# A change to a kernel

A Trainium2 kernel in Tile. Each change is traced through the code before it is run; then its result is given, and at the end why.

## The inputs

From the reference program:

~~~python
D_MODEL = 1024
BATCH = 1
SEQ = 512
DEPTH = 1
SSD_EXPAND = 2
SSD_D_INNER = SSD_EXPAND * D_MODEL
SSD_HEAD_DIM = 64
SSD_N_HEADS = SSD_D_INNER // SSD_HEAD_DIM
SSD_N_GROUPS = 4
SSD_D_STATE = 128
SSD_CONV = 4
SSD_CHUNK = 128
SSD_CONV_DIM = SSD_D_INNER + 2 * SSD_N_GROUPS * SSD_D_STATE
ATT_HEAD_DIM = 64
ATT_N_HEADS = D_MODEL // ATT_HEAD_DIM
ATT_N_KV = 4
ATT_WINDOW = 128
ATT_BLOCK = 128
ATT_SCALE = ATT_HEAD_DIM ** -0.5
ROPE_THETA = 500000.0
ROPE_DIM = ATT_HEAD_DIM // 4
MOE_N_GROUPS = 8
MOE_EXPERTS_PER_GROUP = 8
MOE_N_EXPERTS = MOE_N_GROUPS * MOE_EXPERTS_PER_GROUP
MOE_TOP_K = 2
MOE_D_FF = 256
MOE_BLOCK = 128
RMS_EPS = 1e-6
COL_Z = SSD_D_INNER
COL_XBC = SSD_CONV_DIM
COL_DT = SSD_N_HEADS
COL_Q = ATT_N_HEADS * ATT_HEAD_DIM
COL_K = ATT_N_KV * ATT_HEAD_DIM
COL_V = ATT_N_KV * ATT_HEAD_DIM
COL_GATE = D_MODEL
IN_COLS = COL_Z + COL_XBC + COL_DT + COL_Q + COL_K + COL_V + 2 * COL_GATE
DEPTH_2 = 2
N_META = 16
BLOCK_Q = 128
SB_HEADS = 16
EPS = 1e-6
def setup_inputs(seed=0):
    out = dict(first_inputs(seed))
    for name, value in second_inputs(seed + 1).items():
        if name != "x":
            out[name + "_2"] = value
    return out
def setup_inputs(seed=0):
    import zlib
    import numpy as np
    out = dict(_drawn_inputs(seed))
    spreads = {}
    factors = {'ssd_norm_g': 2.845,
     'q_norm_g': 8.0,
     'k_norm_g': 7.701,
     'sinks': 64.0,
     'b_router_group': 4.063,
     'b_router_expert': 4.328,
     'kv_norm_g_2': 2.823,
     'kv_k_norm_g_2': 6.59,
     'b_norm_g_2': 5.737,
     'b_q_norm_g_2': 5.703,
     'b_subln_g_2': 3.027}
    for name, (base, spread) in spreads.items():
        noise = np.random.default_rng([zlib.crc32(name.encode()), seed]).standard_normal(out[name].shape)
        drawn = base * np.exp(spread * noise) if base else spread * noise
        out[name] = __import__('jax').numpy.asarray(drawn.astype(out[name].dtype))
    for name, factor in factors.items():
        out[name] = (out[name] * factor).astype(out[name].dtype)
    return out
~~~

## The kernel

This version passes the check below. Parts that the changes do not touch are left out, as marked.

~~~python
import math
from contextlib import ExitStack
import numpy as np
import concourse.bass as bass
import concourse.tile as tile
from concourse import mybir
F32 = mybir.dt.float32
F32R = mybir.dt.float32r
BF16 = mybir.dt.bfloat16
I32 = mybir.dt.int32
AF = mybir.ActivationFunctionType
ALU = mybir.AluOpType
AX = mybir.AxisListType
ET = mybir.EngineType
PSUM = bass.MemoryType.PSUM
DRAM = bass.MemoryType.DRAM
# ... lines 17 to 49 left out
class K:
    def __init__(self, ctx, tc, I, O):
        self.ctx, self.tc, self.nc, self.I, self.O = ctx, tc, tc.nc, I, O
# ... lines 53 to 58 left out
        self.st = ctx.enter_context(tc.tile_pool(name="st", bufs=1))
# ... lines 60 to 74 left out
    NS, slot = 48, 516
    CAP, GE = 48, 5
# ... lines 77 to 100 left out
        raw = self.st.tile([128, 2112], F32, tag="raw", bufs=self.NRAW, name="raw")
# ... lines 102 to 105 left out
        raw = self.load(src, w) if raw is None else raw
# ... lines 107 to 110 left out
        h = self.st.tile([128, 2112], F32R, tag="wh", bufs=self.NSPL, name="wh")
# ... lines 112 to 154 left out
    def bc_row(self, src, w, name):
        t = self.cp.tile([128, w], F32, name=name)
        self.nc.gpsimd.dma_start(t, bass.AP(tensor=src.tensor, offset=src.offset, ap=[[0, 128], [1, w]]))
# ... lines 158 to 162 left out
    def weave(self, main, fills, per_step):
        due = 0.0
        for w in main:
            due = min(due, 4.0) + (per_step if per_step is not None else w)
            while due > 0 and fills:
                c = next(fills[0], None)
# ... lines 169 to 180 left out
    def block1_body(self):
        nc, tc, I = self.nc, self.tc, self.I
        sm = self.sm
        self.tc.keep_in_program_order(nc.scalar.preload_act_table_set("natural_log_exp_and_others"))
        xt = []
        for t in range(4):
            xt.append([self.S(name="xa")[:, :512] for _ in range(2)])
            for i in range(2):
                nc.sync.dma_start(xt[t][i], I["x"][t * 128:(t + 1) * 128, 512 * i:512 * (i + 1)])
# ... lines 190 to 196 left out
        ph = [self.P() if k < 6 else self.PD() for k in range(8)]
        for t in range(4):
            for i in range(2):
                j = self.S(name="junk")
                nc.scalar.activation(j[:, :512], xt[t][i], AF.Square, accum_out=s2[:, t, i:i + 1])
            nc.vector.tensor_tensor(ss[:, t:t + 1], s2[:, t, 0:1], s2[:, t, 1:2], op=ALU.add)
            self.rsqrt(r1[:, t:t + 1], ss[:, t:t + 1], 1.0 / D, 1)
            for i in range(2):
                nc.vector.tensor_scalar(xt[t][i], xt[t][i], r1[:, t:t + 1], None, op0=ALU.mult)
            for k in range(8):
                nc.tensor.transpose(ph[k][:, t * 128:(t + 1) * 128], xt[t][k // 4][:, (k % 4) * 128:(k % 4 + 1) * 128], self.ident)
        hh, hl = [], []
        for k in range(8):
            hh.append(self.X("hh"))
            hl.append(self.X("hl"))
            self.split_to(hh[k], hl[k], ph[k], g1[:, k:k + 1])
        del xt
# ... lines 214 to 286 left out
        for n in range(4):
# ... lines 288 to 291 left out
            for t in range(4):
# ... lines 293 to 297 left out
                if n == 3:
                    if t == 2:
                        lg = [self.logits(q, x2[2 * q:2 * q + 2], N) for q in range(2)]
                        next(lg[0])
                    n2 = self.norm2(t, x2[t], N)
                    next(n2)
                    if t == 3:
                        next(lg[1])
                    self.rest([n2])
        self.h2_split(N, 0, 4)
        next(lg[0])
        next(lg[1])
# ... lines 310 to 312 left out
    def norm2_prep(self):
        nc, sm, I = self.nc, self.sm, self.I
# ... lines 315 to 317 left out
        for i in range(2):
            src = I["norm2_g"]
            nc.sync.dma_start(N["g2"][i], bass.AP(tensor=src.tensor, offset=src.offset + 512 * i, ap=[[0, 128], [1, 512]]))
# ... lines 321 to 362 left out
        hT = []
# ... lines 364 to 396 left out
    def router(self):
        nc, pool, rt, CAP = self.nc, self.mt, self.rt, self.CAP
        lg = self.lg
        V = nc.vector
# ... lines 401 to 411 left out
        V.tensor_reduce(el, el4, axis=AX.X, op=ALU.add)
        v1, oh1, f1 = self.first_max(el, 8, "a")
        el2 = T([128, 4, 8], "el2")
        V.scalar_tensor_tensor(el2, oh1, NEG, el, op0=ALU.mult, op1=ALU.add)
        v2, oh2, f2 = self.first_max(el2, 8, "b")
        oh = T([128, 4, 8], "oh12")
        V.tensor_tensor(oh, oh1, oh2, op=ALU.add)
# ... lines 419 to 434 left out
        self.PV.tensor_tensor(e, gl, bc(gm, 8), op=ALU.subtract)
        self.PV.tensor_tensor(e2, v2, v1, op=ALU.subtract)
        nc.scalar.activation(e, e, AF.Exp)
        nc.scalar.activation(e2, e2, AF.Exp)
        self.pin(nc.scalar.preload_act_table_set("silu_and_others"))
        junk = T([128, 2, 4, 64], "jk")
        flat = lambda t: t.rearrange("p k t e -> p (k t) e")
        def pick(src, out):
            V.tensor_tensor(junk, OH, src, op=ALU.mult)
            V.tensor_reduce(out, flat(junk), axis=AX.X, op=ALU.add)
        row = lambda t: t.unsqueeze(1).unsqueeze(1).to_broadcast([128, 2, 4, 64])
        eid, rank, slot = T([128, 8], "eid"), K([128, 8], "rank"), T([128, 8], "slot")
        self.rank = [rank[:, 4 * k:4 * k + 4] for k in range(2)]
        V.tensor_scalar(fg, fg, 8.0 * CAP, 72.0 * CAP, op0=ALU.mult, op1=ALU.add)
        for k, f in enumerate((f1, f2)):
            V.scalar_tensor_tensor(eid[:, 4 * k:4 * k + 4], f, float(CAP), fg, op0=ALU.mult, op1=ALU.add)
        pick(pp[:, :256].rearrange("p (t e) -> p t e", t=4).unsqueeze(1).to_broadcast([128, 2, 4, 64]), rank)
        V.tensor_scalar(slot, rank, float(CAP), 8192.0, op0=ALU.is_ge, op1=ALU.mult)
        V.tensor_tensor(eid, eid, rank, op=ALU.add)
        V.tensor_tensor(slot, slot, eid, op=ALU.add)
        slots = K([128, 8, 16], "slots")
        self.slots = [slots[:, 4 * k:4 * k + 4] for k in range(2)]
        V.scalar_tensor_tensor(slots, self.iota[:, 0:16].unsqueeze(1).to_broadcast([128, 8, 16]), -float(CAP * self.GE), bc(slot, 16, 8), op0=ALU.mult, op1=ALU.add)
        yield
        V = self.PV
        cnt, sta, cum = K([128, 64], "cnt"), K([128, 64], "sta"), T([128, 64], "cum")
        self.cnt, self.sta = cnt, sta
        V.tensor_copy(cnt, pc[:, 0:64])
        V.tensor_tensor_scan(cum, self.ones[:, 0:64], cnt, 0.0, op0=ALU.mult, op1=ALU.add)
        V.tensor_tensor(sta, cum, cnt, op=ALU.subtract)
        sti = self.sti = K([1, 64], "sti", I32)
        V.tensor_copy(sti, sta[0:1])
        mxc = T([1, 1], "mxc")
        V.tensor_reduce(mxc, cnt[0:1], axis=AX.X, op=ALU.max)
        self.mxi = K([1, 1], "mxi", I32)
        V.tensor_copy(self.mxi, mxc)
        pg = T([128, 4], "pgr")
        V.tensor_reduce(pg, e, axis=AX.X, op=ALU.add)
        V.reciprocal(pg, pg)
        V.tensor_scalar(s, e2, 1.0, None, op0=ALU.add)
        V.reciprocal(s, s)
        gw = self.gw = [K([128, 4], "gw0"), K([128, 4], "gw1")]
        V.tensor_tensor(gw[0], s, pg, op=ALU.mult)
        V.tensor_tensor(gw[1], gw[0], e2, op=ALU.mult)
        ab = []
        for k in range(2):
            for t in range(4):
                A, B = [rt.tile([128, n], F32, tag="A" + x, bufs=8, name="A" + x) for x, n in (("a", CAP), ("b", 64))]
                V.tensor_scalar(A, self.iota[:, 0:CAP], self.rank[k][:, t:t + 1], None, op0=ALU.is_equal)
                V.tensor_scalar(B, OH[:, k, t], gw[k][:, t:t + 1], None, op0=ALU.mult)
                ab.append((A, B))
        yield
        pw = self.P()
        for i, (A, B) in enumerate(ab):
            self.pin(nc.tensor.matmul(pw[0:CAP, 0:64], lhsT=A, rhs=B, start=i == 0, stop=i == 7))
        self.wts = K([CAP, 64], "wts")
        V.tensor_copy(self.wts, pw[0:CAP, 0:64])
        yield
        junk = self.mp.tile([128, 512], F32, tag="lo", bufs=2, name="jk").rearrange("p (k t e) -> p k t e", k=2, t=4)
        pos = K([128, 8], "pos")
        self.pos = [pos[:, 4 * k:4 * k + 4] for k in range(2)]
        pick(row(sta), pos)
        V.tensor_tensor(pos, pos, rank, op=ALU.add)
    def moe(self):
        nc, tc, I, CAP = self.nc, self.tc, self.I, self.CAP
        V = nc.vector
        pool = tc.tile_pool
        with pool(name="mt", bufs=1) as self.mt, pool(name="mr", bufs=1) as self.mr, pool(name="mp", bufs=1) as self.mp, ExitStack() as ys:
            self.iota = self.mt.tile([128, 256], F32, name="iota")
            nc.sync.dma_start(self.iota, I["consts"][:, C_IOTA2:])
            self.moe_load(self.NRAW + self.NMP)
            rts = ExitStack()
            self.rt = rts.enter_context(pool(name="rt", bufs=1, side="right"))
            GE = self.GE
            NG = -(-64 // GE)
            self.xgs = [self.mp.tile([128, 8, GE, 64 + CAP], F32R, name=f"xg{i}") for i in range(2)]
            for xg in self.xgs:
                nc.gpsimd.memset(xg[:, :, :, CAP:64].bitcast(F32), 0.0)
            steps = self.router()
            next(steps)
# ... lines 515 to 525 stand in the diff
            for e in range(64):
                g, i = divmod(e, GE)
                A = (xg[:, :, i], W)
                p = self.PD()
                self.expert_m(A, p, 0)
                if e > 1:
                    h = self.expert_t(old)
                self.expert_m(A, p, 1)
                if e == 1:
                    h = self.expert_t(old)
                if e < 63:
                    W = self.expert_w(e + 1)
                if e == 0:
                    next(steps)
                    rts.close()
                    yS = self.yS = ys.enter_context(pool(name="yp", bufs=1)).tile([128, 8, 1088], F32, name="yS")
                    self.pin(nc.gpsimd.memset(yS, 0.0))
                if g < NG - 1:
                    next(x, None)
                sg = self.expert_l(e, p)
                if i == GE - 1:
                    xg = self.xgs[(g + 1) % 2]
                    if g < NG - 2:
                        x = self.group(g + 2)
                        next(x)
                if e == 2:
                    next(steps, None)
# ... lines 553 to 559 stand in the diff
                    self.xs.close()
                    self.hp = self.ctx.enter_context(pool(name="hp", bufs=1, side="right"))
                    hT = [self.hp.tile([128, T2], F32, tag="h", bufs=8, name="hT") for _ in range(8)]
                    PT = self.combine_begin(hT)
            self.expert_d(self.expert_t(old), 63)
            self.combine(hT, PT)
        return hT
# ... lines 567 to 573 stand in the diff
        yield
        V = nc.vector
        xg = self.xgs[g % 2]
        for k in range(0, 8, 2):
            p = self.P()
            for i in range(2):
                for t in range(4):
                    for j, x in enumerate(self.h2):
                        self.pin(nc.tensor.matmul(p[:, 256 * i:256 * i + 256], lhsT=x[2 * t + k // 4][:, (k % 4 + i) * 128:(k % 4 + i + 1) * 128], rhs=perm[:, t],
                                                  start=t == 0 and j == 0, stop=t == 3 and j == 1))
            p4 = p.rearrange("p (k c) -> p k c", k=2)[:, :, 0:CAP * GE].rearrange("p k (e c) -> p k e c", e=GE)
            nc.scalar.activation(xg[:, k:k + 2, :, 0:CAP], p4, AF.Copy)
            V.tensor_tensor(xg[:, k:k + 2, :, 64:64 + CAP], p4, xg[:, k:k + 2, :, 0:CAP].bitcast(F32), op=ALU.subtract)
            yield
    def combine_begin(self, hT):
        nc, I = self.nc, self.I
        V = nc.vector
        with self.tc.tile_pool(name="x2p", bufs=1, side="right") as xp:
            x2 = [self.moe_tile() for _ in range(2)]
            x2 = [x2[t // 2][:, t % 2 * 1024:t % 2 * 1024 + 1024] for t in range(4)]
            mt = xp.tile([16, 1024], F32, name="meta")
# ... lines 595 to 601 stand in the diff
                    A = xp.tile([128, 128], F32, tag="dg", bufs=2, name="dg")
                    V.tensor_scalar(A, self.ident, self.pos[k][:, t:t + 1], None, op0=ALU.mult)
                    nc.tensor.matmul(pr[:, 128 * t:128 * t + 128], lhsT=self.ones, rhs=A, start=True, stop=True)
                self.evac(prow[:, 512 * k:512 * k + 512], pr)
            for k in range(8):
                p = self.P()
                for t in range(4):
                    nc.tensor.transpose(p[:, t * 128:(t + 1) * 128], x2[t][:, k * 128:(k + 1) * 128], self.ident)
                nc.scalar.activation(hT[k][:, 16:528], p, AF.Copy)
            pm = self.P()
            for k in range(8):
                nc.tensor.transpose(pm[:, k * 16:(k + 1) * 16], mt[:, k * 128:(k + 1) * 128], self.ident[0:16, 0:16])
            for k in range(8):
                nc.scalar.activation(hT[k][:, 0:16], pm[:, k * 16:(k + 1) * 16], AF.Copy)
        NG = -(-64 // self.GE)
        PT = self.xgs[NG % 2].rearrange("p k a b -> p (k a b)")[:, 0:4096].rearrange("p (q c) -> p q c", q=8)
        for q in range(8):
            c = self.c[:, C_PIO + q:C_PIO + q + 1]
            V.tensor_scalar(PT[:, q], prow[:, 0:512], c, None, op0=ALU.is_equal)
            V.scalar_tensor_tensor(PT[:, q], prow[:, 512:1024], c, PT[:, q].bitcast(F32), op0=ALU.is_equal, op1=ALU.add)
        return PT
    def combine(self, hT, PT):
        nc = self.nc
        V = nc.vector
        with self.tc.tile_pool(name="cb", bufs=1, side="right") as cb:
            def turn(k):
                Y = [cb.tile([128, 1024], F32R, tag=x, bufs=2, name=x) for x in ("yh", "yl")]
                for h in range(2):
                    p = self.P()
                    for q in range(4):
                        a = 512 * h + 128 * q
                        nc.tensor.transpose(p[:, q * 128:(q + 1) * 128], self.yS[:, k, a:a + 128], self.ident)
                    hs = slice(512 * h, 512 * h + 512)
                    self.split_to(Y[0][:, hs], Y[1][:, hs], p)
                return Y
            def product(k, Y):
                p = self.PD()
                for q in range(8):
                    for i in range(2):
                        nc.tensor.matmul(p, lhsT=Y[i][:, q * 128:(q + 1) * 128], rhs=PT[:, q], start=q == 0 and i == 0, stop=q == 7 and i == 1)
                V.tensor_tensor(hT[k][:, 16:528], hT[k][:, 16:528], p, op=ALU.add)
            Y = turn(0)
            for k in range(8):
                Yn = turn(k + 1) if k < 7 else None
                product(k, Y)
                Y = Yn
    def overflow(self):
        nc, tc, I, CAP = self.nc, self.tc, self.I, self.CAP
        NB, NM = 1024 // CAP + 1, 511 // CAP + 1
        V = nc.vector
# ... lines 652 to 658 stand in the diff
        idx = self.c[:, C_IOTA:C_IOTA + 64]
        with tc.If(full > CAP):
            with tc.tile_pool(name="ov", bufs=1) as ov:
                T = lambda shape, name, dt=F32: ov.tile(shape, dt, name=name)
                nb, cum, B = T([128, 64], "nb"), T([128, 64], "ocum"), T([128, 64], "oB")
                V.memset(nb, 0.0)
                for m in range(1, NM):
                    V.scalar_tensor_tensor(nb, self.cnt, float(CAP * m), nb, op0=ALU.is_gt, op1=ALU.add)
                V.tensor_tensor_scan(cum, self.ones[:, 0:64], nb, 0.0, op0=ALU.mult, op1=ALU.add)
                V.tensor_tensor(B, cum, nb, op=ALU.subtract)
                pio = self.c[:, C_PIO:C_PIO + 1]
                m1, m2, m3 = T([128, 64], "om1"), T([128, 64], "om2"), T([128, 64], "om3")
                V.tensor_scalar(m1, B, pio, None, op0=ALU.is_le)
                V.scalar_tensor_tensor(m2, cum, pio, m1, op0=ALU.is_gt, op1=ALU.mult)
                eb = T([128, 128], "oeb")
                V.memset(eb, 0.0)
                V.tensor_tensor(m1, m2, idx, op=ALU.mult)
                V.tensor_reduce(eb[:, 0:1], m1, axis=AX.X, op=ALU.add)
                V.tensor_scalar(m3, B, -1.0, None, op0=ALU.mult)
                V.tensor_scalar(m3, m3, pio, 1.0, op0=ALU.add, op1=ALU.add)
                V.scalar_tensor_tensor(m3, m3, float(CAP), self.sta, op0=ALU.mult, op1=ALU.add)
                V.tensor_tensor(m1, m2, m3, op=ALU.mult)
                V.tensor_reduce(eb[:, 32:33], m1, axis=AX.X, op=ALU.add)
                nc.tensor.transpose(pa[:, 0:128], eb, self.ident)
                ebi, sbi, nbi = T([1, NB], "oebi", I32), T([1, NB], "osbi", I32), T([1, 1], "onbi", I32)
                V.tensor_copy(ebi, pa[0:1, 0:NB])
                V.tensor_copy(sbi, pa[32:33, 0:NB])
                V.tensor_copy(nbi, cum[0:1, 63:64])
                junk = T([128, 4, 64], "ojk")
                places = []
                for k in range(2):
                    m, bp, pp = T([128, 4], f"om{k}"), T([128, 4], f"obp{k}"), T([128, 4], f"opp{k}")
                    places.append((bp, pp))
                    V.tensor_scalar(m, self.rank[k], float(CAP), None, op0=ALU.is_ge)
                    for j in range(2, NM):
                        V.scalar_tensor_tensor(m, self.rank[k], float(CAP * j), m, op0=ALU.is_ge, op1=ALU.add)
                    V.tensor_tensor(junk, self.OH[k], B.unsqueeze(1).to_broadcast([128, 4, 64]), op=ALU.mult)
                    V.tensor_reduce(bp, junk, axis=AX.X, op=ALU.add)
                    V.scalar_tensor_tensor(bp, m, -1.0, bp, op0=ALU.add, op1=ALU.add)
                    V.scalar_tensor_tensor(pp, m, -float(CAP), self.rank[k], op0=ALU.mult, op1=ALU.add)
                    V.tensor_scalar(m, m, 0.0, 4096.0, op0=ALU.is_equal, op1=ALU.mult)
                    V.tensor_tensor(pp, pp, m, op=ALU.add)
                    for t in range(4):
                        A = ov.tile([128, CAP], F32, tag="oA", bufs=2, name="oA")
                        V.tensor_scalar(A, idx[:, 0:CAP], pp[:, t:t + 1], None, op0=ALU.is_equal)
                        Rt = ov.tile([128, NB], F32, tag="oR", bufs=2, name="oR")
                        V.tensor_scalar(Rt, idx[:, 0:NB], bp[:, t:t + 1], self.gw[k][:, t:t + 1], op0=ALU.is_equal, op1=ALU.mult)
                        nc.tensor.matmul(tab[0:CAP, 0:NB], lhsT=A, rhs=Rt, start=k == 0 and t == 0, stop=k == 1 and t == 3)
                wt = T([CAP, NB], "owt")
                V.tensor_copy(wt, tab[0:CAP, 0:NB])
                ci = T([128, 1], "oci")
                V.memset(ci, 0.0)
                n = nc.values_load(nbi[0:1, 0:1], min_val=0, max_val=NB, skip_runtime_bounds_check_because="1024 rows fill 1024 / CAP further blocks at most")
                with tc.For_i(0, n, 1) as i:
                    ex = nc.values_load(ebi[0:1, bass.ds(i, 1)], engines=[ET.SP], min_val=0, max_val=63,
                                        skip_runtime_bounds_check_because="an expert's number")
                    so = nc.values_load(sbi[0:1, bass.ds(i, 1)], engines=[ET.DVE], min_val=0, max_val=1024,
                                        skip_runtime_bounds_check_because="a place among 1024 rows")
                    wc = ov.tile([CAP, 1], F32, name="owc")
                    V.tensor_copy(wc, wt[:, bass.ds(i, 1)])
                    perm = [ov.tile([128, CAP], F32, tag="opm", bufs=4, name="opm") for _ in range(4)]
                    inb = [ov.tile([128, 4], F32, name=f"oin{k}") for k in range(2)]
                    for k, (bp, pp) in enumerate(places):
                        V.tensor_scalar(inb[k], bp, ci, None, op0=ALU.is_equal)
                        for t in range(4):
                            A = perm[t] if k == 0 else ov.tile([128, CAP], F32, tag="oA", bufs=2, name="oA")
                            V.tensor_scalar(A, idx[:, 0:CAP], pp[:, t:t + 1], inb[k][:, t:t + 1], op0=ALU.is_equal, op1=ALU.mult)
                            if k:
                                V.tensor_tensor(perm[t], perm[t], A, op=ALU.add)
                    V.tensor_scalar(ci, ci, 1.0, None, op0=ALU.add)
                    for k in range(8):
                        for t in range(4):
                            for x, h2 in enumerate(self.h2):
                                nc.tensor.matmul(po[:, k * CAP:(k + 1) * CAP], lhsT=h2[2 * t + k // 4][:, (k % 4) * 128:(k % 4 + 1) * 128].bitcast(F32), rhs=perm[t],
# ... lines 733 to 754 stand in the diff
            e, j = self.morder.pop(0)
            raw = self.moe_tile()
            self.pin(self.nc.sync.dma_start(raw, self.I["w_moe"][e, j]))
            self.mw[e, j] = raw
    def moe_tile(self):
        x = (self.mn - 2) % (self.NRAW + self.NMP)
        pool, b = (self.mr, self.NMP) if x < self.NMP and self.mn > 1 else (self.st, self.NRAW)
        self.mn += 1
        return pool.tile([128, 2112], F32, tag="raw", bufs=b, name="mraw")[:, :2048]
    def moe_raw(self, e, j):
        while (e, j) not in self.mw:
            self.moe_load(1)
        return self.mw.pop((e, j))
    def expert_w(self, e):
        nc = self.nc
        first = e == 0
        W = []
        for i in range(2):
            raw = self.moe_raw(e, i)
            h, l = [self.st.tile([128, 2112], F32R, tag=x, bufs=self.NSPL, name="m" + x)[:, :2048] for x in ("wh", "wl")]
            for k, c in enumerate((slice(0, 1024), slice(1024, 2048))):
                x = nc.scalar.activation(h[:, c], raw[:, c], AF.Copy)
                if first:
                    self.pin(x)
                eng = nc.gpsimd if first or e == 1 and i and k else self.PV if e == 2 else nc.vector
                eng.tensor_tensor(l[:, c], raw[:, c], h[:, c].bitcast(F32), op=ALU.subtract)
            W.append((h.rearrange("p (k c) -> p k c", k=8), l.rearrange("p (k c) -> p k c", k=8)))
        return W
    def expert_m(self, A, p, i):
        xc, W = A
        for k in range(8):
            for j, w in enumerate(W[i]):
                self.pin(self.nc.tensor.matmul(p[0:64 + self.CAP, 256 * i:256 * i + 256], lhsT=xc[:, k, 0:64 + self.CAP], rhs=w[:, k], start=k == 0 and j == 0, stop=k == 7 and j == 1))
    def expert_l(self, e, p):
        nc, mp, CAP = self.nc, self.mp, self.CAP
        V = nc.vector
        lo = mp.tile([128, 512], F32, tag="lo", bufs=2, name="lo")[0:CAP]
        nc.scalar.activation(lo, p[64:64 + CAP, :], AF.Copy)
        V.tensor_tensor(lo, p[0:CAP, :], lo, op=ALU.add)
        sg = mp.tile([CAP, 256], F32, tag="sg", bufs=2, name="sg")
        nc.scalar.activation(sg, lo[:, 0:256], AF.Silu)
        V.scalar_tensor_tensor(sg, sg, self.wts[:, e:e + 1], lo[:, 256:512], op0=ALU.mult, op1=ALU.mult)
        return sg
    def expert_t(self, sg):
        nc, CAP = self.nc, self.CAP
        pt = self.P()
        for f in range(2):
            self.pin(nc.tensor.transpose(pt[:, f * CAP:(f + 1) * CAP], sg[:, f * 128:(f + 1) * 128], self.ident[0:CAP, 0:CAP]))
        hT = self.mp.tile([128, 2 * CAP], F32, tag="hT", bufs=2, name="hT")
        self.evac(hT, pt[:, :2 * CAP])
        return hT
    def expert_d(self, hT, e):
        nc, CAP = self.nc, self.CAP
        wd = self.moe_raw(e, 2)
        s = nc.values_load(self.sti[0:1, e:e + 1], engines=[ET.Activation], min_val=0, max_val=1024,
                           skip_runtime_bounds_check_because="a sum of counts that add up to 1024")
        py = self.P()
        for m in range(8):
            for f in range(2):
                self.pin(nc.tensor.matmul(py[:, m * CAP:(m + 1) * CAP], lhsT=wd[:, 1024 * f + 128 * m:1024 * f + 128 * m + 128],
                                          rhs=hT[:, f * CAP:(f + 1) * CAP], start=f == 0, stop=f == 1))
        nc.scalar.activation(self.yS[:, :, bass.ds(s, CAP)], py[:, :8 * CAP].rearrange("p (m c) -> p m c", m=8), AF.Copy)
    def sincos(self, posi):
        nc, sm = self.nc, self.sm
        pf = sm.tile([128, 4], F32, name="posf")
        nc.vector.tensor_copy(pf, posi)
        ang = sm.tile([128, 4, 8], F32, name="ang")
        inv = self.c[:, C_INVF:C_INVF + 8]
        for t in range(4):
            nc.vector.tensor_scalar(ang[:, t], inv, pf[:, t:t + 1], None, op0=ALU.mult)
        magic = 12582912.0
        c1 = 6.28125
        c2 = 0.00193500518798828125
        c3 = 2 * math.pi - c1 - c2
        out = []
        for q, name in ((0.25, "cos"), (0.0, "sin")):
            n = sm.tile([128, 4, 8], F32, name="rn" + name)
            r = sm.tile([128, 4, 8], F32, name=name)
            nc.vector.tensor_scalar(n, ang, 1.0 / (2 * math.pi), q, op0=ALU.mult, op1=ALU.add)
            nc.vector.tensor_scalar(n, n, magic, None, op0=ALU.add)
# ... lines 835 to 877 left out
        at = self.S(name="acT")
# ... lines 879 to 1230 left out
    def ssd_b(self, g, c, G, A, dskT):
# ... lines 1232 to 1236 left out
        py = self.P()
        for hf in range(2):
            m, bc = A["m", hf], A["bc"][hf]
            for j in range(4):
                jj = 4 * hf + j
                o = py[64 * (jj % 2):64 * (jj % 2) + 64, (jj // 2) * 128:(jj // 2 + 1) * 128]
# ... lines 1243 to 1256 left out
        for i in range(4):
            x = G["xs"][i][:, ct]
            nc.vector.scalar_tensor_tensor(x, x, dskT[:, 4 * g + i:4 * g + i + 1],
                                           py[:, i * 128:(i + 1) * 128], op0=ALU.mult, op1=ALU.add)
# ... lines 1261 to 1298 left out
        nc, I = self.nc, self.I
# ... lines 1300 to 1307 left out
        hT, N = self.layer_a(hT, gcol["a_norm_g"], gcol["mlp_g0"])
        N = self.mlp(hT, N, 0)
        del hT
        hT, N = self.layer_b(N, gcol["b_norm_g"], gcol["kv_norm_g"], gcol["mlp_g1"])
# ... lines 1312 to 1335 left out
    def norm_end(self, N, tiles, row=True):
        nc, sm = self.nc, self.sm
        V = nc.vector
# ... lines 1339 to 1368 left out
        wh, wl = W
# ... lines 1370 to 1377 left out
        wh, wl = W
# ... lines 1379 to 1385 left out
        V = self.nc.vector
# ... lines 1387 to 1420 left out
        hT = [self.H8() for _ in range(8)]
# ... lines 1422 to 1442 left out
    def out_proj(self, src, k0, k1, xh, xl, hT, spans, off, out=None, N=None):
        V = self.nc.vector
# ... lines 1445 to 1458 left out
        V = self.nc.vector
# ... lines 1460 to 1494 left out
        V = nc.vector
# ... lines 1496 to 1499 left out
        st = 0 if b < 2 else 256
# ... lines 1501 to 1516 left out
        V.tensor_scalar(tt, zz, 40.0, None, op0=ALU.min)
        nc.scalar.activation(tt, tt, AF.Exp)
        nc.scalar.activation(tt, tt, AF.Ln, bias=1.0)
        V.tensor_tensor(tt, tt, zz, op=ALU.max)
# ... lines 1521 to 1527 left out
        V = nc.vector
        hg, j = head
        z, t, sh, sl, st, pad, nk, n = S.pop(("a", j, b))
# ... lines 1531 to 1561 left out
        nc, I = self.nc, self.I
        V = nc.vector
# ... lines 1564 to 1640 left out
    def layer_b(self, N, bg, kvg, g1):
        nc, I = self.nc, self.I
        V = nc.vector
# ... lines 1644 to 1652 left out
        V.tensor_scalar(qg, qg, 0.125, None, op0=ALU.mult)
# ... lines 1654 to 1664 left out
        def both(a, b):
            for x in a:
                next(b, None)
# ... lines 1668 to 1687 left out
        def attn():
            todo, outs = [], []
            def step():
                h, i, w = todo.pop(0)
                self.diff_T(h, i, w)
                if i == 3:
                    need(names[(None, 0, 3, 4)[h // 2]] if h // 2 else None)
                    outs.append(self.diff_out(h, vt, sg, oh, ol))
                    next(outs[-1])
            def norm():
                if outs and next(outs[0], 1):
# ... lines 1699 to 1719 left out
        hT = [ho[k] if k < 4 else self.H8() for k in range(8)]
# ... lines 1721 to 1726 left out
        V = self.nc.vector
# ... lines 1728 to 1738 left out
        nc, sm, I = self.nc, self.sm, self.I
        V = nc.vector
# ... lines 1741 to 1746 left out
        V.tensor_reduce(s, pr, axis=AX.X, op=ALU.add)
# ... lines 1748 to 1750 left out
        V.tensor_scalar(lam, lam, init, None, op0=ALU.add)
# ... lines 1752 to 1754 left out
    def qk_proj(self, wsrc, half, xs, tiles, tk, g, late=None):
# ... lines 1756 to 1769 left out
        V = nc.vector
# ... lines 1771 to 1799 left out
    def diff_scores(self, h, i, qT, kT, lam):
        nc, sm = self.nc, self.sm
        V = nc.vector
# ... lines 1803 to 1807 left out
        ds = sm.tile([128, 2, 2], F32, tag="dds", bufs=3, name="dds")
# ... lines 1809 to 1827 left out
        for m in range(2):
            for x, (a, b) in enumerate(spans):
                nc.scalar.activation(pr[m][:, a:b], ps[m, x][:, :b - a], AF.Exp, bias=nm[:, m:m + 1], accum_out=ds[:, m, x:x + 1])
        if ns == 2:
            V.tensor_reduce(dd, ds, axis=AX.X, op=ALU.add)
            V.reciprocal(dd, dd)
        else:
            V.reciprocal(dd, ds[:, :, 0])
# ... lines 1836 to 1854 left out
        V = nc.vector
# ... lines 1856 to 1873 left out
        V.tensor_tensor(t, r, r, op=ALU.mult)
        V.scalar_tensor_tensor(t, sq, -0.5, t, op0=ALU.mult, op1=ALU.mult)
        V.scalar_tensor_tensor(r, t, 1.5, r, op0=ALU.add, op1=ALU.mult)
        V.tensor_tensor(r, o, r, op=ALU.mult)
# ... lines 1878 to 1885 left out
def layout(i):
# ... lines 1887 to 1924 left out
    a["w_moe"] = m
# ... lines 1926 to 1959 left out
~~~

## The check

Each version is built for the chip and then run in the instruction-level simulator with its race detector on. The run must end, and the outputs must be finite and agree with the reference within bounds. A version can fail by a data race, a semaphore race, a deadlock, NaN or inf, wrong values, a read of memory that it has not written, or a refusal by the build. The simulator fills memory that was never written with NaN and refuses most reads of bytes that still belong to an earlier tile. Tile gives a tile its slot at its first write; tiles of one tag take their slots in the order in which the code first writes them, while other ready work may be reordered; a deadlock over slots is found when the kernel is built.

## Change 1, to the kernel above

~~~diff
--- before.py
+++ after.py
@@ -515,11 +515,10 @@
             x = self.group(0)
             next(x)
             next(steps)
-            x1 = self.group(1)
-            next(x1)
             for _ in x:
                 pass
-            x = x1
+            x = self.group(1)
+            next(x)
             W = self.W0
             old = None
             xg = self.xgs[0]
@@ -553,7 +552,7 @@
                 if e:
                     self.expert_d(h, e - 1)
                 old = sg
-                if e == 4:
+                if e == GE - 2:
                     self.overflow()
                 if e == 59:
                     self.h2 = None
@@ -567,7 +566,7 @@
     def group(self, g):
         nc, CAP, GE = self.nc, self.CAP, self.GE
         V = self.PV
-        perm = self.mp.tile([128, 4, 256], F32R, tag="perm", bufs=2, name="perm")
+        perm = self.mp.tile([128, 4, 256], F32R, tag="perm", bufs=1, name="perm")
         for t in range(4):
             V.tensor_scalar(perm[:, t], self.iota, self.slots[0][:, t, g:g + 1], None, op0=ALU.is_equal)
             V.scalar_tensor_tensor(perm[:, t], self.iota, self.slots[1][:, t, g:g + 1], perm[:, t].bitcast(F32), op0=ALU.is_equal, op1=ALU.add)
@@ -595,7 +594,7 @@
             for t in range(4):
                 nc.sync.dma_start(x2[t], self.x2_d[t * 128:(t + 1) * 128])
             nc.sync.dma_start(mt, I["meta"])
-            prow = self.mp.tile([128, 4, 256], F32R, tag="perm", bufs=2, name="prow").rearrange("p a b -> p (a b)").bitcast(F32)
+            prow = self.mp.tile([128, 4, 256], F32R, tag="perm", bufs=1, name="prow").rearrange("p a b -> p (a b)").bitcast(F32)
             for k in range(2):
                 pr = self.P()
                 for t in range(4):
@@ -652,7 +651,7 @@
         full = nc.values_load(self.mxi[0:1, 0:1], min_val=0, max_val=512,
                               skip_runtime_bounds_check_because="a token goes to an expert once at most")
         pa, tab, ph, pq, py, po = [self.P() for _ in range(6)]
-        w = self.moe_tile()
+        w = self.mp.tile([128, 4, 256], F32R, tag="perm", bufs=1, name="ow").rearrange("p a b -> p (a b)").bitcast(F32)
         hid = self.mp.tile([CAP, 256], F32, tag="sg", bufs=2, name="ohid")
         hT = self.mp.tile([128, 2 * CAP], F32, tag="hT", bufs=2, name="ohT")
         xt = self.mp.tile([128, 512], F32, tag="lo", bufs=2, name="oxt")[:, :8 * CAP]
@@ -733,22 +732,23 @@
                                                  start=t == 0 and x == 0, stop=t == 3 and x == 1)
                     V.tensor_copy(xt, po[:, :8 * CAP])
                     for j in range(2):
-                        nc.sync.dma_start(w, I["w_moe"][bass.ds(ex, 1), j].rearrange("o p c -> (o p) c"))
                         for k in range(8):
-                            nc.tensor.matmul(ph[0:CAP, 256 * j:256 * j + 256], lhsT=xt[:, k * CAP:(k + 1) * CAP], rhs=w[:, k * 256:(k + 1) * 256],
+                            if k % 4 == 0:
+                                nc.sync.dma_start(w, I["w_moe"][bass.ds(ex, 1), j, :, 256 * k:256 * k + 1024].rearrange("o p c -> (o p) c"))
+                            nc.tensor.matmul(ph[0:CAP, 256 * j:256 * j + 256], lhsT=xt[:, k * CAP:(k + 1) * CAP], rhs=w[:, k % 4 * 256:k % 4 * 256 + 256],
                                              start=k == 0, stop=k == 7)
-                    nc.sync.dma_start(w, I["w_moe"][bass.ds(ex, 1), 2].rearrange("o p c -> (o p) c"))
                     nc.scalar.activation(hid, ph[0:CAP, 0:256], AF.Silu)
                     V.scalar_tensor_tensor(hid, hid, wc, ph[0:CAP, 256:512], op0=ALU.mult, op1=ALU.mult)
                     for f in range(2):
                         nc.tensor.transpose(pq[:, f * CAP:(f + 1) * CAP], hid[:, f * 128:(f + 1) * 128], self.ident[0:CAP, 0:CAP])
                     V.tensor_copy(hT, pq[:, :2 * CAP])
-                    for m in range(8):
-                        for f in range(2):
-                            nc.tensor.matmul(py[:, m * CAP:(m + 1) * CAP], lhsT=w[:, 1024 * f + 128 * m:1024 * f + 128 * m + 128],
-                                             rhs=hT[:, f * CAP:(f + 1) * CAP], start=f == 0, stop=f == 1)
                     y = self.yS[:, :, bass.ds(so, CAP)]
-                    V.tensor_tensor(y, y, py[:, :8 * CAP].rearrange("p (m c) -> p m c", m=8), op=ALU.add)
+                    for f in range(2):
+                        nc.sync.dma_start(w, I["w_moe"][bass.ds(ex, 1), 2, :, 1024 * f:1024 * f + 1024].rearrange("o p c -> (o p) c"))
+                        for m in range(8):
+                            nc.tensor.matmul(py[:, m * CAP:(m + 1) * CAP], lhsT=w[:, 128 * m:128 * m + 128],
+                                             rhs=hT[:, f * CAP:(f + 1) * CAP], start=True, stop=True)
+                        V.tensor_tensor(y, y, py[:, :8 * CAP].rearrange("p (m c) -> p m c", m=8), op=ALU.add)
     NMP = 2
     def moe_load(self, n):
         for _ in range(n):
~~~

### Trace

1. Hunks in order.
 - `moe`: group(0) is drained before group(1) is created and primed; tag `perm`.
 - Overflow moves from `e == 4` to `e == GE - 2`, which is 3.
 - `perm` goes from bufs=2 to bufs=1 in `group`, and `prow` likewise.
 - In `overflow`, `w` leaves the `raw` rotation and becomes a `perm` tile viewed as 1024 F32 columns.
 - Weights arrive in half tiles: two DMAs per j, two for matrix 2; `py` is added to `y` once per f, with start and stop both True.

2. Prelude, slot 0 of `perm`. `next(x)` of group(0) writes perm; `next(steps)` makes the A/B tiles on `self.PV`; `for _ in x` issues k=0,2,4,6, whose matmuls are the only readers of perm. Only then does group(1) write its perm. Could DVE hold back something that those matmuls need? Their PSUM tiles are emptied by the ACT copy and by the subtraction on V, both issued ahead of group(1)'s perm writes. Every wait points backward in the code.

3. Loop, e=0..4. Group(1) has stopped at its first yield. `next(x, None)` gives k=0 at e=0, k=2 at e=1, k=4 at e=2, k=6 at e=3, and only the end of the generator at e=4. So the last reader of perm(1) is issued at e=3, before `overflow()` in that same trip. At e=4, `i == GE - 1` holds, and group(2) is created and writes perm.

4. Is a perm tile live and unread when overflow wants the single slot? At e=3 the order is perm(1) readers, then `ow` (first written by the DMA inside the loop), then perm(2) at e=4. With the call at e=4, perm(2) would have held the slot with its readers still ahead at e=5; at e=3 that does not arise, since GE-2=3 is exactly the trip of k=6.

5. Middle and last trips. At e=9 group(3) takes the slot after group(2)'s k=6 at e=8. The last one, group(12), is created at e=54 (g=10 < 11), with k=6 at e=58. `prow` is first written in `combine_begin` at e=59, after those reads. `PT` sits in `xgs[1]`, whose last user is expert 59's `expert_m`, issued earlier in that trip. Nothing there needs a second perm slot.

6. Other tiles that overflow takes, one trip earlier. At e=3, `sg` of expert 3 is still awaited by `expert_t` at e=4; `ohid` takes the slot of sg(2), which the transpose of e=3 has read. sg(4) is first written after the transpose at e=4. `hT` from e=3 is consumed by `expert_d(h, 2)` before the call. Both earlier `lo` tiles are finished. The six `self.P()` tiles: group(1)'s p at k=6 and expert_d's py both have their evacuations issued before the call, and p from `PD` has been read by `expert_l`. No tile is held over that would close a cycle.

7. Data used by overflow at e=3: `cnt, sta, mxi, rank, gw` come from steps before e=0; `OH` is also used by the `pick` at e=2, after `rts.close()`, so it outlives rt. `yS` is created and zeroed at e=0. `self.h2` lives until e=59. `pos`, made at e=2, is not read in overflow. All have writers ahead.

8. Does moving the addition ahead of expert 3's store lose rows? `expert_d` overwrites columns sta[e]..sta[e]+47. Overflow adds at sta+48 and upward, inside cnt. An earlier expert's store ends at sta'+48 <= sta+48, and a later one starts at or after sta+cnt. Example: cnt=60, sta=100: the main store covers 100..147, overflow 148..195, of which 160..195 receive zeros because perm's columns there are zero. The next expert begins at 160 and may store before or after; adding zero changes nothing. Maximum column is 1024+48=1072, below 1088. The order is immaterial.

9. Operand shapes. perm is 4·256 = 1024 four-byte elements per partition; `ow` bitcast gives [128,1024]. For k=0 the DMA reads columns 0:1024, for k=4 columns 1024:2048. The matmul reads `k % 4 * 256`: k=3 gives 768:1024, k=4 gives 0:256 of the second half, which is source 1024:1280, as before. k=7 gives 768:1024, source 1792:2048. For matrix 2, f=1 loads 1024:2048 and m=7 reads 896:1024, source 1920:2048. The indices match the replaced ones. The DRAM view keeps o, p, c after the j index, with o of size 1, so `(o p) c` is [128,1024]. The operands stay F32, as the old w was; the F32R view of this tile is never read.

10. Reuse of w within a trip: DMA, 4 matmuls, DMA, 4 matmuls. The second DMA overwrites bytes that the first matmuls read; both go through one tile, so the dependency is tracked and gets a semaphore wait, as the old per-j reloads did. The accumulation in `ph` for one j remains open across the DMA, but no other start into ph's bank falls between: k=0 clears, k=1..7 add. j=1's start clears the bank's bits, and the Trainium skill's page on PSUM says that this leaves the data, so j=0's finished columns survive.

11. `py` at f=0: eight single products with start=True, 48 columns each, 384 in all, in one bank. Each start clears bits for the bank but no other region needs further accumulation. DVE then adds them to y. At f=1 all eight are overwritten, after DVE's read of the same PSUM tile, a tracked WAR on the same bank. y gets h0·w0 and then h1·w1, which is the old sum up to rounding. Had start been False for f=1, f=0 would have been counted twice; it is True.

12. The `raw` rotation: `self.mn` no longer advances in overflow, so later tiles alternate without the extra step. Each `moe_tile` chooses its pool by the same modulus, and each load is taken through `self.mw` by (e, j), not by slot number. The two `x2` tiles at e=59 may fall in other slots, but every earlier raw reader is issued before or tied by name. NRAW's value is left out; no printed line depends on it.

13. Space: mp loses one 4096-byte slot per partition and gains none. The DVE additions to y have one PSUM input, and DMA touches only DRAM and SBUF; both legal.

14. Forecast: the riskiest new access is `ow`'s DMA into the only perm slot between group(1) and group(2). It is closed by `next(x, None)` at e=3 issuing k=6 before `overflow()`, with group(2) created only at e=4. No fault was found in the traced places; a pass is expected, with residual doubt over slot handling of a tile first written inside the conditional loop.

Verdict before the run: it passes the check (chance of passing: 86 in 100).

### Result

The version passed the check.

## Why change 1 passed

A near version deadlocked:

~~~text
DeadlockException: Deadlock detected!
Tile mraw_8927 (needed by I-8928, InstDMACopy from kernel.py::757) is waiting for a slot of tag 'raw' of pool 'st' (bufs=3); all of that tag's slots are held by mraw_8815, mraw_8917, mraw_8919.
Tile ow_8486 (needed by I-8490, BassTileConditionalBlock from kernel.py::659) is waiting for a slot of tag 'perm' of pool 'mp' (bufs=1); all of that tag's slots are held by perm_8443.
Tile mwh_8827 (needed by I-8829, InstActivation from kernel.py::776) is waiting for a slot of tag 'wh' of pool 'st' (bufs=2); all of that tag's slots are held by mwh_8431, mwh_8819.
[cut]
~~~

From that version to this one:

~~~diff
--- before.py
+++ after.py
@@ -553,5 +553,5 @@
                     self.expert_d(h, e - 1)
                 old = sg
-                if e == 4:
+                if e == GE - 2:
                     self.overflow()
                 if e == 59:
~~~

The change leaves tag `perm` one slot (`bufs=1`), shared by `group`'s `perm`, overflow's `ow` and later `prow`. A tile of that tag gets the slot only when the previous tile's readers have finished.

In the loop, group(1) is already primed, so `next(x, None)` issues k=0, 2, 4, 6 at e=0, 1, 2, 3. With `GE` 5, `if e == GE - 2` calls `self.overflow()` at e=3, after the k=6 matmuls. Group(2) first writes its `perm` at e=4, under `if i == GE - 1`, after overflow. The slot passes perm(1), `ow`, perm(2).

With `if e == 4`, `x = self.group(g + 2)` and `next(x)` stand in the same trip before the call. Group(2)'s `perm` then takes the slot, while its matmuls come at e=5 to 8, after the conditional block. The message matches: `ow_8486`, needed by a `BassTileConditionalBlock`, waits for `perm`, "held by perm_8443"; that this is group(2)'s tile is likely. The `raw` and `wh` waits likely follow from the stalled order. The Tile rule that tiles of one tag are first written in code order, together with the message, decides the case.

On a chip. No chip run of this version is shown, and a pass in the simulator leaves that open.

The trace in hindsight. The forecast was right. Steps 3 and 4 decided it: they counted k=6 at e=3 and named in advance the fault of the call at e=4, which the near version's message then showed.

Step 2 is false in "whose matmuls are the only readers of perm": `scalar_tensor_tensor` also reads `perm[:, t].bitcast(F32)`, before the first yield. Step 11 is false in "f=0 would have been counted twice": by the Trainium skill's page on PSUM each start clears the whole bank's bits, so after f=0 only m=7's 48 columns would still accumulate, and the other 336 would be overwritten (not run).

The pass settles the doubt about a tile first written inside the conditional. Step 12 is false in "no printed line depends on it": `moe_tile` takes its modulus and its `bufs` from `self.NRAW`, and `self.moe_load(self.NRAW + self.NMP)` takes its count from it. The near version's message prints bufs=3 for `raw` in `st`. Step 7 rested on left-out lines for `OH`.

To carry over. When a tag is cut to one slot and a further tile joins it, place all of the new tile's writes and reads in the trip order: after the previous tile's last reader is issued and before the next tile's first write.
